# A change to a kernel

A Trainium2 kernel in raw Bass for eight cores. Each change is traced through the code before it is run; then its result is given, and at the end why.

## The inputs

From the reference program:

~~~python
D_MODEL = 1024
BATCH = 8
SEQ = 4096
DEPTH = 1
MIX_WIDTH = D_MODEL
ATT_HEAD_DIM = 64
ATT_HEADS = (MIX_WIDTH // 2) // ATT_HEAD_DIM
ATT_KV_HEADS = max(1, ATT_HEADS // 4)
ATT_GROUP = ATT_HEADS // ATT_KV_HEADS
ATT_SCALE = ATT_HEAD_DIM ** -0.5
WINDOW = 128
BLOCK = WINDOW
N_BUCKETS = 32
MAX_DISTANCE = 128
HG_DK = 128
HG_DV = 128
HG_HEADS = (MIX_WIDTH // 2) // HG_DV
CHUNK = 64
N_EXPERTS = 32
TOP_K = 4
D_FF = D_MODEL
SWIGLU_LIMIT = 7.0
SWIGLU_ALPHA = 1.702
EPS = 1e-5
ATT_Q = ATT_HEADS * ATT_HEAD_DIM
ATT_KV = ATT_KV_HEADS * ATT_HEAD_DIM
HG_K = HG_HEADS * HG_DK
HG_V = HG_HEADS * HG_DV
OUT_IN = ATT_Q + HG_V
IN_SIZES = (ATT_Q, ATT_KV, ATT_KV, HG_K, HG_K, HG_V, HG_V)
IN_COLS = sum(IN_SIZES)
IN_SPLITS = tuple(sum(IN_SIZES[:j + 1]) for j in range(len(IN_SIZES) - 1))
kernel_name = 'hymba_swa_sink_hgrn2_moe_adaln'
def setup_inputs(seed: int = 0) -> dict:
    key = jax.random.key(seed)
    ks = jax.random.split(key, 24)
    f32 = jnp.float32
    L = DEPTH
    def nrm(k, shape, scale):
        return scale * jax.random.normal(k, shape, f32)
    return {
        'x': nrm(ks[0], (BATCH, SEQ, D_MODEL), 1.0),
        'c': nrm(ks[1], (BATCH, D_MODEL), 1.0),
        'w_ada': nrm(ks[2], (L, D_MODEL, 6 * D_MODEL), 0.5 * D_MODEL ** -0.5),
        'b_ada': nrm(ks[3], (L, 6 * D_MODEL), 0.02),
        'g_mix': 1.0 + nrm(ks[4], (L, D_MODEL), 0.02),
        'w_in': nrm(ks[5], (L, D_MODEL, IN_COLS), D_MODEL ** -0.5),
        'b_in': nrm(ks[6], (L, IN_COLS), 0.02),
        'attn_sinks': nrm(ks[7], (L, ATT_HEADS), 0.5),
        'rel_bias': nrm(ks[8], (N_BUCKETS, ATT_HEADS), 0.5),
        'hg_lb': nrm(ks[9], (L + 1, HG_K), 1.0),
        'hg_norm_w': 1.0 + nrm(ks[10], (L, HG_DV), 0.02),
        'w_out': nrm(ks[11], (L, OUT_IN, D_MODEL), OUT_IN ** -0.5),
        'b_out': nrm(ks[12], (L, D_MODEL), 0.02),
        'g_ffn': 1.0 + nrm(ks[13], (L, D_MODEL), 0.02),
        'w_router': nrm(ks[14], (L, D_MODEL, N_EXPERTS), D_MODEL ** -0.5),
        'b_router': nrm(ks[15], (L, N_EXPERTS), 0.01),
        'w_gate_up': nrm(ks[16], (L, N_EXPERTS, D_MODEL, 2 * D_FF), D_MODEL ** -0.5),
        'b_gate_up': nrm(ks[17], (L, N_EXPERTS, 2 * D_FF), 0.02),
        'w_down': nrm(ks[18], (L, N_EXPERTS, D_FF, D_MODEL), D_FF ** -0.5),
        'b_down': nrm(ks[19], (L, N_EXPERTS, D_MODEL), 0.02),
        'g_final': 1.0 + nrm(ks[20], (D_MODEL,), 0.02),
    }
~~~

## The kernel

This version passes the check below. Parts that the changes do not touch are left out, as marked.

~~~python
import contextlib
import math
import numpy as np
import concourse.bass as bass
import concourse.mybir as mybir
from concourse.bass_utils import run_bass_kernel_spmd
F32 = mybir.dt.float32
BF16 = mybir.dt.bfloat16
AF = mybir.ActivationFunctionType
ALU = mybir.AluOpType
AX = mybir.AxisListType
D = 1024
NE = 32
EPS = 1e-5
ATT_SCALE = 64 ** -0.5
IN_COLS = 2816
NEG = -30000.0
PV_C, PV_GMIX, PV_GFFN, PV_BADA, PV_BIN, PV_BQ, PV_LB, PV_NW, PV_SINK, PV_BGU = 0, 8, 16, 24, 72, 94, 98, 106, 107, 111
NPV = PV_BGU + 512
TT = 256
STRIDE = 4096
NS = TT // 128
MAXT = 4 * 4096 // TT + NE // 2
I32 = mybir.dt.int32
# ... lines 25 to 27 left out
OP_NS = {"pe": 230, "act": 620, "dve": 700, "pool": 1270, "sp": 80}
LAT_NS = {"pe": 250, "act": 180, "dve": 120, "pool": 180, "sp": 0}
class Sched:
    STREAMS = ("pe", "act", "dve", "pool", "sp")
    def __init__(self):
        self.ops = {s: [] for s in self.STREAMS}
        self.last_write = {}
        self.readers = {}
        self.dma_counts = {}
        self.last_dma = {}
        self.recorded = []
    def add(self, stream, fn, r=(), w=(), dma=None, ns=None, lat=None, act_set=None):
        op = _Op()
        op.ns = ns if ns is not None else (950 if stream == "pool" and dma else OP_NS[stream])
        op.lat = lat if lat is not None else (4000 if dma else LAT_NS[stream])
        op.act_set, op.n = act_set, len(self.recorded)
        self.recorded.append(op)
        op.stream, op.fn, op.dma, op.sig, op.tok = stream, fn, dma is not None, False, None
        pr = [x for x in r if x.startswith("pb")]
        if pr:
            r = [x for x in r if not x.startswith("pb")]
            w = list(w) + pr
        deps = {}
        for x in r:
            d = self.last_write.get(x)
            if d is not None:
                deps[id(d)] = (d, True)
        for x in w:
            d = self.last_write.get(x)
            if d is not None and id(d) not in deps:
                deps[id(d)] = (d, False)
            for rd in self.readers.get(x, ()):
                if id(rd) not in deps:
                    deps[id(rd)] = (rd, False)
        op.deps = []
        op.after = [d for d, raw in deps.values()]
        op.chain = None
        if dma is not None:
            if dma in self.last_dma and id(self.last_dma[dma]) not in deps:
                op.chain = self.last_dma[dma]
            self.last_dma[dma] = op
        for d, raw in deps.values():
            if d.dma or d.stream != stream or op.dma:
                need = True
            else:
                need = stream != "pe"
            if need:
                op.deps.append(d)
                d.sig = True
        for x in r:
            self.readers.setdefault(x, []).append(op)
        for x in w:
            self.last_write[x] = op
            self.readers[x] = []
        if op.dma:
            c = self.dma_counts.get(dma, 0) + 16
            self.dma_counts[dma] = c
            op.tok = (("dma", dma), c)
        self.ops[stream].append(op)
        return op
    def hop(self, op, user):
        if user.chain is op or (user.stream == op.stream == "pe"):
            return 0
        return op.lat
    def links(self):
        before = [sorted({d.n for d in op.after} | ({op.chain.n} if op.chain is not None else set())) for op in self.recorded]
        users = [[] for _ in before]
        for i, ids in enumerate(before):
            for d in ids:
                users[d].append(i)
        return before, users
# ... lines 99 to 137 left out
    def order(self, rounds):
        ops = self.recorded
        before, users = self.links()
        def hop(i, u):
            return self.hop(ops[i], ops[u])
        path = [0] * len(ops)
        for i in range(len(ops) - 1, -1, -1):
            path[i] = ops[i].ns + max([hop(i, u) + path[u] for u in users[i]], default=0)
        best = None
        rank = [-x for x in path]
        for r in range(rounds):
            seq, end = self.place(before, users, hop, rank, True)
            if best is None or max(end) < best[0]:
                best = (max(end), seq)
            if r + 1 < rounds:
                _, back = self.place(users, before, lambda i, u: hop(u, i), [-x for x in end], False)
                rank = [-x for x in back]
        self.ops = {s: [ops[i] for i in best[1] if ops[i].stream == s] for s in self.STREAMS}
        return best[0]
    def emit(self, nc, es, tag):
        for s in self.STREAMS:
            c = 0
            for op in self.ops[s]:
                if not op.dma and op.sig:
                    c += 1
                    op.tok = (("eng", s), c)
        keys = [("eng", s) for s in self.STREAMS] + [("dma", k) for k in self.dma_counts]
        sems = {}
        for k in keys:
            sems[k] = es.enter_context(nc.semaphore("%s_%s_%s" % (tag, k[0], k[1])))
        with nc.Block() as block:
            sched = self
            def run_stream(s, eng):
                waited = {}
                for op in sched.ops[s]:
                    need = {}
                    for d in op.deps:
                        k, v = d.tok
                        if k[0] == "dma" and k[1].startswith("T:"):
                            v = sched.dma_counts[k[1]]
                        if need.get(k, 0) < v:
                            need[k] = v
                    for k, v in need.items():
                        if waited.get(k, 0) < v:
                            eng.wait_ge(sems[k], v)
                            waited[k] = v
                    ins = op.fn(eng)
                    if op.dma:
                        ins.then_inc(sems[op.tok[0]], 16)
                    elif op.sig:
                        ins.then_inc(sems[op.tok[0]], 1)
                if s == "sp":
                    for k, c in sched.dma_counts.items():
                        if waited.get(("dma", k), 0) < c:
                            eng.wait_ge(sems[("dma", k)], c)
            @block.tensor
            def _(e):
                run_stream("pe", e)
            @block.scalar
            def _(e):
                run_stream("act", e)
            @block.vector
            def _(e):
                run_stream("dve", e)
            @block.gpsimd
            def _(e):
                run_stream("pool", e)
            @block.sync
            def _(e):
                run_stream("sp", e)
def moe(nc, keep, WG0, WD0, gt2bc, AB, pv, identb, cnt, pad, w_gu, w_dn, hs, ys):
    with contextlib.ExitStack() as es:
        def sb(name, shape, dt=F32):
            return es.enter_context(nc.sbuf_tensor(name, list(shape), dt))
        def sem(name):
            return keep.enter_context(nc.semaphore("m_" + name))
        NW = 3
        WG = [WG0]
        WD = [WD0]
        for i in range(1, NW):
            WG.append(sb("WG%d" % i, [128, 8, 2 * D], BF16))
            WD.append(sb("WD%d" % i, [128, 8, D], BF16))
        hrow = sb("hrow", [128, NS, D], BF16)
        hTm = sb("hTm", [128, 8, TT], BF16)
        aTm = sb("aTm", [128, 8, TT], BF16)
        GB = sb("GB", [128, 2, TT])
        UB = sb("UB", [128, 3, TT])
        SB_ = sb("SB", [128, 2, TT])
        XB = sb("XB", [128, 2, TT])
        Y = sb("Y", [128, NS, D])
        ZT = sb("ZT", [128, D], BF16)
        PG = [es.enter_context(nc.psum_tensor("pg%d" % i, [128, 512], F32)) for i in range(2)]
        PT = [es.enter_context(nc.psum_tensor("pt%d" % i, [128, 4, TT], BF16)) for i in range(2)]
        PD = [es.enter_context(nc.psum_tensor("pd%d" % i, [128, 512], F32)) for i in range(2 * NS)]
        zr, hld, hfree, hTr, tr_, gur, guf, gr, sgr, dv, actr, dr, yr, yst, wf = [
            sem(n) for n in ("zr", "hld", "hfree", "hTr", "tr", "gur", "guf", "gr", "sgr", "dv", "actr", "dr", "yr", "yst", "wf")]
        wl, wd, fl = [[sem("%s%d" % (n, i)) for i in range(NW + 1)] for n in ("wl", "wd", "fl")]
        def take(e, s, n=1):
            e.wait_ge(s, n).then_inc(s, -n)
        def free(e, v):
            h = v.val
            if isinstance(h, bass.RegisterHandles):
                h = h.handles[0]
            e.free_register(h)
        def each_tile(e, regs, ex, body):
            for reg, c in zip(regs, (NE + ex, 2 * NE + ex)):
                e.reg_load(reg, cnt[0:1, c:c + 1])
            with e.If_ne(regs[0], 0):
                with e.Fori(0, regs[0]) as i:
                    body(NS)
                free(e, i)
            e.end_ifs()
            with e.If_ne(regs[1], 0):
                body(1)
            e.end_ifs()
        def counts(e):
            return e.alloc_register("nfull"), e.alloc_register("nhalf")
        with nc.Block() as block:
            @block.sync
            def _(e):
                regs = counts(e)
                row = e.alloc_register("row")
                def load(ns):
                    w = ns * 128
                    take(e, hfree)
                    v = e.snap(row, min_val=0, max_val=NE * STRIDE - w)
                    e.dma_start(out=hrow[:, 0:ns, :], in_=hs[bass.DynSlice(v, w), :].rearrange("(s p) c -> p s c", p=128)).then_inc(hld, 16)
                    vc = e.get_value_cache()
                    free(e, vc.lookup(v * D))
                    free(e, vc.lookup(v * D * 2))
                    free(e, v)
                    e.reg_add(row, row, w)
                e.wait_ge(zr, 1)
                for ex in range(NE):
                    e.wait_ge(fl[ex % (NW + 1)], 16 * (ex // (NW + 1) + 1))
                    e.reg_mov(row, ex * STRIDE)
                    each_tile(e, regs, ex, load)
                take(e, hfree)
                e.dma_start(out=hrow[:, 0, :], in_=hs[0:128, :]).then_inc(hld, 16)
            def transposes(e):
                take(e, hld, 16)
                for sub in range(NS):
                    for kc in range(8):
                        ins = e.transpose(out=PT[kc // 4][:, kc % 4, sub * 128:(sub + 1) * 128], in_=hrow[:, sub, kc * 128:(kc + 1) * 128], identity=identb[:, :])
                ins.then_inc(tr_, 1)
            @block.tensor
            def _(e):
                regs = counts(e)
                e.wait_ge(zr, 1)
                transposes(e)
                for ex in range(NE):
                    W, WDs = WG[ex % NW], WD[ex % NW]
                    def body(ns):
                        w = ns * 128
                        take(e, hTr)
                        for c in range(8):
                            take(e, guf)
                            for gu in range(2):
                                for kc in range(8):
                                    ins = e.matmul(PG[c % 2][:, gu * w:(gu + 1) * w], lhsT=W[:, kc, c * 256 + gu:c * 256 + 256:2], rhs=hTm[:, kc, 0:w],
                                                   start=(kc == 0), stop=(kc == 7))
                            ins.then_inc(gur, 1)
                        transposes(e)
                        for kc in range(8):
                            take(e, actr)
                            for sub in range(ns):
                                for dh in range(2):
                                    ins = e.matmul(PD[sub * 2 + dh][:, :], lhsT=aTm[:, kc, sub * 128:(sub + 1) * 128],
                                                   rhs=WDs[:, kc, dh * 512:(dh + 1) * 512], start=(kc == 0), stop=(kc == 7))
                        ins.then_inc(dr, 1)
                    loads = ex // NW + (1 if ex % NW else 0)
                    if loads:
                        e.wait_ge(wl[ex % NW], 64 * loads)
                        e.wait_ge(wd[ex % NW], 32 * loads)
                    each_tile(e, regs, ex, body)
            def evict_T(e):
                take(e, tr_)
                for kc in range(8):
                    ins = e.activation(out=hTm[:, kc, :], in_=PT[kc // 4][:, kc % 4, :], func=AF.Identity,
                                       scale=AB[:, 16 + kc:17 + kc], bias=AB[:, 24 + kc:25 + kc])
                ins.then_inc(hTr, 1)
                e.sem_inc(hfree, 1)
            @block.scalar
            def _(e):
                regs = counts(e)
                row = e.alloc_register("yrow")
                e.reg_mov(row, 0)
                e.sem_inc(hfree, 1)
                evict_T(e)
                def body(ns):
                    w = ns * 128
                    for c in range(8):
                        take(e, gr)
                        e.activation(out=SB_[:, c % 2, 0:w], in_=GB[:, c % 2, 0:w], func=AF.Sigmoid, scale=1.702).then_inc(sgr, 1)
                    evict_T(e)
                    take(e, yr)
                    v = e.snap(row, min_val=0, max_val=MAXT * TT - w)
                    e.dma_start(out=ys[bass.DynSlice(v, w), :].rearrange("(s p) c -> p s c", p=128), in_=Y[:, 0:ns, :]).then_inc(yst, 16)
                    vc = e.get_value_cache()
                    free(e, vc.lookup(v * D))
                    free(e, vc.lookup(v * D * 4))
                    free(e, v)
                    e.reg_add(row, row, w)
                for ex in range(NE):
                    each_tile(e, regs, ex, body)
                e.wait_ge(yst, 16)
            @block.vector
            def _(e):
                regs = counts(e)
                e.sem_inc(guf, 2)
                e.sem_inc(yst, 16)
                for ex in range(NE):
                    def body(ns):
                        w = ns * 128
                        def mul_sig(c):
                            take(e, sgr)
                            e.tensor_tensor(out=XB[:, c % 2, 0:w], in0=GB[:, c % 2, 0:w], in1=SB_[:, c % 2, 0:w], op=ALU.mult).then_inc(dv, 1)
                        def act_out(c):
                            take(e, dv)
                            e.scalar_tensor_tensor(out=aTm[:, c, 0:w], in0=UB[:, c % 3, 0:w], scalar=8.0, in1=XB[:, c % 2, 0:w],
                                                   op0=ALU.min, op1=ALU.mult).then_inc(actr, 1)
                        for c in range(8):
                            bc = PV_BGU + ex * 16 + c * 2
                            if c >= 2:
                                act_out(c - 2)
                            take(e, gur)
                            e.tensor_scalar(GB[:, c % 2, 0:w], PG[c % 2][:, 0:w], pv[:, bc:bc + 1], 7.0, op0=ALU.add, op1=ALU.min).then_inc(gr, 1)
                            e.tensor_scalar(UB[:, c % 3, 0:w], PG[c % 2][:, w:2 * w], pv[:, bc + 1:bc + 2], -6.0, op0=ALU.add, op1=ALU.max).then_inc(guf, 1)
                            if c >= 1:
                                mul_sig(c - 1)
                        mul_sig(7)
                        act_out(6)
                        act_out(7)
                        take(e, yst, 16)
                        take(e, dr)
                        for sub in range(ns):
                            for dh in range(2):
                                ins = e.tensor_tensor(out=Y[:, sub, dh * 512:(dh + 1) * 512], in0=PD[sub * 2 + dh][:, :],
                                                      in1=gt2bc[:, dh * 512:(dh + 1) * 512], op=ALU.mult)
                        ins.then_inc(yr, 1)
                    each_tile(e, regs, ex, body)
                    e.sem_inc(wf, 1)
            @block.gpsimd
            def _(e):
                def load_w(ex):
                    b = ex % NW
                    for q in range(4):
                        e.dma_start(out=WG[b][:, 2 * q:2 * q + 2, :],
                                    in_=w_gu[ex, q * 256:(q + 1) * 256, :].rearrange("(k p) n -> p k n", p=128)).then_inc(wl[b], 16)
                    for q in range(2):
                        e.dma_start(out=WD[b][:, 4 * q:4 * q + 4, :],
                                    in_=w_dn[ex, q * 512:(q + 1) * 512, :].rearrange("(k p) n -> p k n", p=128)).then_inc(wd[b], 16)
                e.memset(hrow[:, 1, :], 0.0)
                e.memset(ZT[:, :], 0.0).then_inc(zr, 1)
                def fill(ex):
                    e.indirect_dma_start(out=hs, out_offset=bass.IndirectOffsetOnAxis(ap=pad[:, ex:ex + 1], axis=0),
                                         in_=ZT[:, :], in_offset=None).then_inc(fl[ex % (NW + 1)], 16)
                e.wait_ge(zr, 1)
                fill(0)
                for ex in range(NE):
                    if ex >= NW:
                        e.wait_ge(wf, ex - NW + 1)
                    if ex:
                        load_w(ex)
                    if ex + 1 < NE:
                        fill(ex + 1)
def final(nc, keep, acc, ys, gfin, b_dn, cst, gt2bc, comb, W4a, IDa, POSa, adj, iota_e, out, SEQ):
    S = Sched()
    NB = 5
    NG = 5
    NT = SEQ // 128
    with contextlib.ExitStack() as es:
        def sb(name, shape, dt=F32):
            return es.enter_context(nc.sbuf_tensor(name, list(shape), dt))
        XF = sb("XF", [128, NB, D])
        G = sb("G", [128, NG * 4, D])
        OF = sb("OF", [128, 2, D])
        SQ = sb("SQf", [128, D], BF16)
        gfbc = sb("gfbc", [128, D])
        st = sb("st", [128, 3 * NB])
        OH = sb("OHf", [128, 4 * (NT - 1), NE])
        PF = sb("PF", [128, NT, 4])
        PI = sb("PI", [128, NT, 4], I32)
        bdn = sb("bdn", [32, D])
        idf = sb("idf", [128, 128])
        CT = sb("CTf", [32, 2, 128])
        PC = [es.enter_context(nc.psum_tensor("pc%d" % i, [128, 512], F32)) for i in range(2)]
        PF2 = [es.enter_context(nc.psum_tensor("pf%d" % i, [128, 512], F32)) for i in range(4)]
        S.add("sp", lambda e: e.dma_start(out=bdn[:, :], in_=b_dn), w=["bdn"], dma="bdn")
        S.add("sp", lambda e: e.dma_start(out=idf[:, :], in_=cst[:, 0:128]), w=["idf"], dma="idf")
        S.add("sp", lambda e: e.dma_start(out=gfbc[:, :], in_=gfin.partition_broadcast(128)), w=["gf"], dma="gf")
        def rows_of(t0, t1):
            n4 = 4 * (t1 - t0)
            oh = OH[:, 0:n4, :]
            ida, pf, pi, pos = [a[:, t0:t1, :].rearrange("p t k -> p (t k)") for a in (IDa, PF, PI, POSa)]
            pin = ["PI%d" % t for t in range(t0, t1)]
            S.add("dve", lambda e: e.tensor_tensor(out=oh, in0=iota_e.unsqueeze(1).to_broadcast([128, n4, NE]),
                                                   in1=ida.unsqueeze(2).to_broadcast([128, n4, NE]), op=ALU.is_equal), w=["OH"])
            S.add("dve", lambda e: e.tensor_tensor(out=oh, in0=oh, in1=adj[:, :].unsqueeze(1).to_broadcast([128, n4, NE]), op=ALU.mult),
                  r=["OH"], w=["OH"])
            S.add("dve", lambda e: e.tensor_reduce(out=pf, in_=oh, axis=AX.X, op=ALU.add), r=["OH"], w=["PF"])
            S.add("dve", lambda e: e.tensor_tensor(out=pi, in0=pf, in1=pos, op=ALU.add), r=["PF"], w=pin)
        def load(t):
            b = t % NB
            S.add("sp", lambda e: e.dma_start(out=XF[:, b, :], in_=acc[t * 128:(t + 1) * 128, :]), w=["X%d" % b], dma="x%d" % b)
        def gather(t):
            for k in range(4):
                gk = (t % NG) * 4 + k
                S.add("pool", lambda e, k=k, gk=gk: e.indirect_dma_start(out=G[:, gk, :], out_offset=None, in_=ys,
                                                                         in_offset=bass.IndirectOffsetOnAxis(ap=PI[:, t, k:k + 1], axis=0)),
                      r=["PI%d" % t], w=["G%d" % gk], dma="g%d" % gk)
        def bias(t):
            p = t % 2
            S.add("pe", lambda e: e.transpose(out=PC[p][0:32, 0:128], in_=comb[:, t, :], identity=idf[:, :]), r=["idf"], w=["pbc%d" % p])
            S.add("act", lambda e: e.copy(out=CT[:, p, :], in_=PC[p][0:32, 0:128]), r=["pbc%d" % p], w=["CT%d" % p])
            for dh in range(2):
                q = 2 * p + dh
                S.add("pe", lambda e, dh=dh, q=q: e.matmul(PF2[q][:, :], lhsT=CT[:, p, :], rhs=bdn[:, dh * 512:(dh + 1) * 512], start=True, stop=True),
                      r=["CT%d" % p, "bdn"], w=["pbf%d" % q])
        def combine(t):
# ... lines 458 to 463 left out
            for k in range(4):
                gk = (t % NG) * 4 + k
                S.add("dve", lambda e, k=k, gk=gk: e.scalar_tensor_tensor(out=XF[:, b, :], in0=G[:, gk, :], scalar=W4a[:, t, k:k + 1],
                                                                          in1=XF[:, b, :], op0=ALU.mult, op1=ALU.add),
                      r=["G%d" % gk, "X%d" % b], w=["X%d" % b])
            S.add("act", lambda e: e.activation(out=SQ[:, :], in_=XF[:, b, :], func=AF.Square, accum_out=ss), r=["X%d" % b], w=["SQ", "ss%d" % b])
            S.add("act", lambda e: e.activation(out=rs, in_=ss, func=AF.Ln, scale=1.0 / D, bias=EPS), r=["ss%d" % b], w=["rs%d" % b])
            S.add("act", lambda e: e.activation(out=rstd, in_=rs, func=AF.Exp, scale=-0.5), r=["rs%d" % b], w=["rt%d" % b])
        def finish(t):
            b, o = t % NB, t % 2
            rstd = st[:, 3 * b + 2:3 * b + 3]
            S.add("dve", lambda e: e.scalar_tensor_tensor(out=OF[:, o, :], in0=XF[:, b, :], scalar=rstd, in1=gfbc[:, :], op0=ALU.mult, op1=ALU.mult),
                  r=["X%d" % b, "rt%d" % b, "gf"], w=["O%d" % o])
            S.add("act", lambda e: e.dma_start(out=out[t * 128:(t + 1) * 128, :], in_=OF[:, o, :]), r=["O%d" % o], w=["out%d" % t], dma="o%d" % o)
        rows_of(0, 1)
        rows_of(1, NT)
        S.add("dve", lambda e: e.tensor_tensor(out=bdn[:, :], in0=bdn[:, :], in1=gt2bc[0:32, :], op=ALU.mult), r=["bdn"], w=["bdn"])
        for t in range(min(NB, NT)):
            load(t)
        for t in range(min(NG, NT)):
            gather(t)
        bias(0)
        for t in range(NT):
            if t + 1 < NT:
                bias(t + 1)
            combine(t)
            if t + NG < NT:
                gather(t + NG)
            if t >= 1:
                finish(t - 1)
                if t - 1 + NB < NT:
                    load(t - 1 + NB)
        finish(NT - 1)
        S.emit(nc, keep, "f")
def build(SEQ=4096):
    nc = bass.Bass("TRN2", target_bir_lowering=False)
    NGRP = SEQ // 1024
    def din(name, shape):
        return nc.dram_tensor(name, list(shape), F32, kind="ExternalInput").ap()
# ... lines 503 to 515 left out
    brt = din("brt", [1, NE])
    w_gu = din("w_gu", [NE, D, 2 * D])
    w_dn = din("w_dn", [NE, D, D])
    b_dn = din("b_dn", [NE, D])
    gfin = din("gfin", [1, D])
    out = nc.dram_tensor("out", [SEQ, D], F32, kind="ExternalOutput").ap()
    scr = nc.dram_tensor("scr", [8, 2, 256], F32, kind="Internal").ap()
    hs = nc.dram_tensor("hs", [NE * STRIDE, D], BF16, kind="Internal").ap()
    ys = nc.dram_tensor("ys", [MAXT * TT, D], F32, kind="Internal").ap()
    acc = nc.dram_tensor("acc", [SEQ, D], F32, kind="Internal").ap()
    S = Sched()
    lane_stack = []
    def A(stream, fn, r=(), w=(), dma=None, **kw):
        if lane_stack:
            lane_stack[-1].append((stream, fn, tuple(r), tuple(w), dma, kw))
        else:
            S.add(stream, fn, r=r, w=w, dma=dma, **kw)
    def record(*calls):
        lane_stack.append([])
        for f, *args in calls:
            f(*args)
        return lane_stack.pop()
    def weave(*lanes):
        lanes = [ln for ln in lanes if ln]
        pos = [0] * len(lanes)
        while True:
            live = [i for i in range(len(lanes)) if pos[i] < len(lanes[i])]
            if not live:
                break
            i = min(live, key=lambda j: pos[j] / len(lanes[j]))
            stream, fn, r, w, dm, kw = lanes[i][pos[i]]
            A(stream, fn, r=r, w=w, dma=dm, **kw)
            pos[i] += 1
    with contextlib.ExitStack() as keep, contextlib.ExitStack() as es:
        def sbk(name, shape, dt=F32):
            return keep.enter_context(nc.sbuf_tensor(name, list(shape), dt))
        def sb(name, shape, dt=F32):
            return es.enter_context(nc.sbuf_tensor(name, list(shape), dt))
        def psum(name, shape, dt=F32):
            return es.enter_context(nc.psum_tensor(name, list(shape), dt))
        NTOK = SEQ // 128
        NSL = SEQ // 512
        gt2bc = sbk("gt2bc", [128, D])
        pv = sbk("pv", [128, NPV])
        identb = sbk("identb", [128, 128], BF16)
        cnt = sbk("cnt", [1, 3 * NE], I32)
        W4a = sbk("W4a", [128, NTOK, 4])
        IDa = sbk("IDa", [128, NTOK, 4])
        POSa = sbk("POSa", [128, NTOK, 4])
        cst2t = sbk("cst2t", [128, 256])
        adj = sbk("adj", [128, NE])
        AB = sbk("AB", [128, 32])
        comb = sbk("comb", [128, NTOK, NE])
        pad = sbk("pad", [128, NE], I32)
        WG0 = sbk("WG0", [128, 8, 2 * D], BF16)
        WD0 = sbk("WD0", [128, 8, D], BF16)
        flat = WG0[:, :, :].rearrange("p a b -> p (a b)")
        HG = flat[:, 0:12288].bitcast(F32).rearrange("p (a b) -> p a b", b=512)
# ... lines 574 to 579 left out
        RING = 4
        Wd = sb("Wd", [128, 8, D], BF16)
        G2 = sb("G2", [128, 9, 512])
        AT = sb("AT", [128, 2, 512])
        den = sb("den", [128, 2, 256])
        PTb = sb("PTb", [128, 4, 512], BF16)
        BS = sb("BS", [128, 7, 512], BF16)
        XSb = sb("XSb", [128, 4, 512], BF16)
        E = sb("E", [128, 2, 8, 128])
# ... lines 589 to 609 left out
        KDT = sb("KDT", [128, 4, 128], BF16)
        state = sb("state", [128, 4, 128])
        ST = sb("ST", [128, 7, 128])
        statebf = sb("statebf", [128, 4, 128], BF16)
        SBF = sb("SBF", [128, 7, 128], BF16)
# ... lines 615 to 617 left out
        PB = [psum("pb%d" % i, [128, 512]) for i in range(7)]
        PBh = psum("pbh", [128, 1024], BF16)
        N0, N1, S0, AV, G0, G1, R0 = range(7)
        def pbn(i):
            return "pb%d" % i
        lbd, lb, oml, esink = sm[:, 8:12], sm[:, 12:16], sm[:, 16:20], sm[:, 20:24]
        def rings(n):
            c = [0]
            def nxt():
                c[0] += 1
                return (c[0] - 1) % n
            return nxt
# ... lines 630 to 633 left out
        def dma(eng, out_, in_, r=(), w=(), key=None, **kw):
            A(eng, lambda e: e.dma_start(out=out_, in_=in_), r=r, w=w, dma=key, **kw)
        def v3(ap, c=4):
            return ap.rearrange("p (c q) -> p c q", c=c)
        def lowp(fn):
            def g(e):
                with nc.allow_low_precision("sum of masked terms with one non-zero, or small integers"):
                    return fn(e)
            return g
        def hg(i):
            return HG[:, i, :]
        def g2(i):
            return G2[:, i, :]
        HGN = ["hg%d" % i for i in range(12)]
# ... lines 648 to 687 left out
        HIN = ["hiA0", "hiA1"]
# ... lines 689 to 767 left out
        def stats(xt, xres, junk, jres, col, tag):
            c0 = sm[:, col:col + 1]
            A("act", lambda e: e.activation(out=junk, in_=xt, func=AF.Square, accum_out=c0), r=xres, w=jres + ["ss" + tag], ns=1250)
            A("act", lambda e: e.activation(out=c0, in_=c0, func=AF.Ln, scale=1.0 / D, bias=EPS), r=["ss" + tag], w=["ss" + tag], ns=200, act_set="ex")
            A("act", lambda e: e.activation(out=c0, in_=c0, func=AF.Exp, scale=-0.5), r=["ss" + tag], w=["ss" + tag], ns=200, act_set="ex")
            return c0
        def load_w(blk):
            k = w_next()
            dma("pool", ring[:, k, :, :], w_in[:, blk * 256:(blk + 1) * 256].rearrange("(kc p) n -> p kc n", p=128), w=["ring%d" % k], key="ring%d" % k, lat=6000)
            return k
        def fm(k, c0, pb):
            for kc in range(8):
                A("pe", lambda e, kc=kc: e.matmul(PB[pb][:, :], lhsT=ring[:, k, kc, c0:c0 + 128], rhs=hT[:, kc, :], start=(kc == 0), stop=(kc == 7)),
                  r=["ring%d" % k] + ["hT%d" % t for t in range(2)], w=[pbn(pb)])
        def nbank():
            return (N0, N1)[nb_next()]
        def gbank():
            return (G0, G1)[gb_next()]
# ... lines 786 to 904 left out
        def halves(ap, BL):
            q = ap.rearrange("p (n j) -> p n j", j=BL)
            return q[:, :, BL // 2:BL], q[:, :, 0:BL // 2]
        def hgrn(s, h):
            p = s % 2
            slot = h
            QF, GS, SG = hg(slot), hg(4 + slot), hg(8 + slot)
# ... lines 912 to 1026 left out
        OH, OW, RK = rt[:, 64:192], rt[:, 192:320], rt[:, 320:352]
        I8, POSI = iu[:, 0:8], iu[:, 8:12]
        iota_e, ebase = cst2t[:, 128:160], cst2t[:, 160:192]
        def ke(ap):
            return ap.rearrange("p (k e) -> p k e", k=4)
        def ek(ap):
            return ap.rearrange("p (k e) -> p e k", k=4)
        def overk(ap):
            return ap.unsqueeze(1).to_broadcast([128, 4, NE])
        def overe(ap):
            return ap.unsqueeze(2).to_broadcast([128, 4, NE])
        def router(t):
# ... lines 1039 to 1070 left out
            A("dve", lambda e: e.tensor_copy(out=POSI, in_=POS), r=["POS"], w=["POSI"], ns=250)
            A("dve", lambda e: e.reduce_sum(out=SMC, in_=EX, axis=AX.X), r=["EX"], w=["SMC"], ns=150)
            A("dve", lambda e: e.reciprocal(out=SMC, in_=SMC), r=["SMC"], w=["SMC"], ns=160)
            A("dve", lambda e: e.tensor_scalar(W4, EX, SMC, None, op0=ALU.mult), r=["EX", "SMC"], w=["W4"], ns=230)
            A("dve", lambda e: e.tensor_tensor(out=ke(OW), in0=ke(OH), in1=overe(W4), op=ALU.mult), r=["OH", "W4"], w=["OW"], ns=330)
            A("dve", lambda e: e.tensor_reduce(out=cb, in_=ek(OW), axis=AX.X, op=ALU.add), r=["OW"], w=[cbn], ns=370)
            for k in range(4):
                A("pool", lambda e, k=k: e.indirect_dma_start(
                    out=hs, out_offset=bass.IndirectOffsetOnAxis(ap=POSI[:, k:k + 1], axis=0), in_=hx[:, b, :], in_offset=None),
                  r=[hxn, "POSI"], w=["hs_%d_%d" % (t, k)], dma="hx%d" % b, ns=1150)
        def routers(s):
            for i in range(4):
                router(s * 4 + i)
        def zeros(s):
            nz = (MAXT - 4 * SEQ // TT) // (NSL - 4)
            for j in range(4 * SEQ // TT + (s - 2) * nz, 4 * SEQ // TT + (s - 1) * nz):
                for q in range(NS):
                    dma("sp", ys[j * TT + q * 128:j * TT + (q + 1) * 128, :].rearrange("p (a c) -> p a c", c=128),
                        zt[:, :].unsqueeze(1).to_broadcast([128, 8, 128]), r=["zt", "kTm%d" % (s % 2)], key="zy%d" % s)
        def heads(s):
            for h in range(4):
                hgrn(s, h)
# ... lines 1093 to 1096 left out
        for s in range(NSL):
            lane_i = [(inproj, s, 1), (attention, s)]
            if s + 1 < NSL:
                lane_i += [(norm_in, s + 1), (qkv, s + 1), (inproj, s + 1, 0)]
            lane_r = [(zeros, s)] if 2 <= s < NSL - 2 else []
            if s > 0:
                lane_r += [(routers, s - 1)]
# ... lines 1104 to 1106 left out
        for q in range(4):
            dma("pool", WG0[:, 2 * q:2 * q + 2, :], w_gu[0, q * 256:(q + 1) * 256, :].rearrange("(k p) n -> p k n", p=128),
                w=HGN[4 * q:4 * q + 4] if q < 3 else ["hT0", "hT1"], key="wg%d" % q)
        for q in range(2):
            dma("pool", WD0[:, 4 * q:4 * q + 4, :], w_dn[0, q * 512:(q + 1) * 512, :].rearrange("(k p) n -> p k n", p=128),
                w=["ring%d" % (2 * q), "ring%d" % (2 * q + 1)], key="wd%d" % q)
        A("pe", lambda e: e.matmul(PB[R0][:, 0:NE], lhsT=onesb[:, :], rhs=selb[:, 1, :], start=True, stop=True), r=["onesb", "selsum"], w=[pbn(R0)])
        CN, NB, NH, NT, CU, P0, P1 = [x1[:, 1, j * NE:(j + 1) * NE] for j in range(7)]
        prow, spare = cst2t[:, 224:225], x1[:, 1, 7 * NE:7 * NE + 1]
        q3 = x1[:, 0, :].rearrange("p (e j) -> p e j", j=32)
        A("dve", lambda e: e.tensor_copy(out=CN, in_=PB[R0][:, 0:NE]), r=[pbn(R0)], w=["x1_1"])
        A("dve", lambda e: e.tensor_tensor(out=q3, in0=CN.unsqueeze(2).to_broadcast([128, NE, 32]),
                                           in1=cst2t[:, 192:224].unsqueeze(1).to_broadcast([128, NE, 32]), op=ALU.is_gt),
          r=["x1_1", "cst2"], w=["x1_0"])
        A("dve", lambda e: e.tensor_reduce(out=NT, in_=q3, axis=AX.X, op=ALU.add), r=["x1_0"], w=["x1_1"])
        A("dve", lambda e: e.tensor_reduce(out=NB, in_=q3[:, :, 1:32:2], axis=AX.X, op=ALU.add), r=["x1_0"], w=["x1_1"])
        A("dve", lambda e: e.scalar_tensor_tensor(out=NH, in0=NB, scalar=-2.0, in1=NT, op0=ALU.mult, op1=ALU.add), r=["x1_1"], w=["x1_1"])
        A("dve", lambda e: e.tensor_copy(out=cnt[:, :], in_=x1[0:1, 1, 0:3 * NE]), r=["x1_1"], w=["cnt"])
        A("dve", lambda e: e.tensor_tensor_scan(out=CU, data0=onesf[:, 0:NE], data1=NT, initial=0.0, op0=ALU.mult, op1=ALU.add),
          r=["x1_1", "onesf"], w=["x1_1"])
        A("dve", lambda e: e.tensor_tensor(out=CU, in0=CU, in1=NT, op=ALU.subtract), r=["x1_1"], w=["x1_1"])
        A("dve", lambda e: e.scalar_tensor_tensor(out=adj[:, :], in0=CU, scalar=128.0, in1=ebase, op0=ALU.mult, op1=ALU.subtract),
          r=["x1_1", "cst2"], w=["adj"])
        A("dve", lambda e: e.tensor_scalar(P1, CN, 4096.0, 4096.0, op0=ALU.is_lt, op1=ALU.mult), r=["x1_1"], w=["x1_1"])
        A("dve", lambda e: e.scalar_tensor_tensor(out=P1, in0=P1, scalar=-1.0, in1=ebase, op0=ALU.add, op1=ALU.add), r=["x1_1", "cst2"], w=["x1_1"])
        A("dve", lambda e: e.tensor_reduce(out=spare, in_=P1, axis=AX.X, op=ALU.max), r=["x1_1"], w=["x1_1"])
        A("dve", lambda e: e.tensor_scalar(P0, CN, prow, None, op0=ALU.add), r=["x1_1", "cst2"], w=["x1_1"])
        A("dve", lambda e: e.tensor_scalar(P1, P0, 4096.0, None, op0=ALU.is_lt), r=["x1_1"], w=["x1_1"])
        A("dve", lambda e: e.tensor_tensor(out=P0, in0=P0, in1=ebase, op=ALU.add), r=["x1_1", "cst2"], w=["x1_1"])
        A("dve", lambda e: e.tensor_scalar(P0, P0, spare, None, op0=ALU.subtract), r=["x1_1"], w=["x1_1"])
        A("dve", lambda e: e.tensor_tensor(out=P0, in0=P0, in1=P1, op=ALU.mult), r=["x1_1"], w=["x1_1"])
        A("dve", lambda e: e.tensor_scalar(pad[:, :], P0, spare, None, op0=ALU.add), r=["x1_1"], w=["pad"])
        S.order(12)
        S.emit(nc, keep, "a")
        es.close()
        moe(nc, keep, WG0, WD0, gt2bc, AB, pv, identb, cnt, pad, w_gu, w_dn, hs, ys)
        final(nc, keep, acc, ys, gfin, b_dn, cst, gt2bc, comb, W4a, IDa, POSa, adj, iota_e, out, SEQ)
    return nc
def _t5_bucket(dist):
    n = np.maximum(dist, 0)
    nf = np.maximum(n, 1).astype(np.float32)
    large = 16 + (np.log(nf / np.float32(16)) / np.float32(math.log(128 / 16)) * np.float32(16)).astype(np.int32)
    large = np.minimum(large, 31)
    return np.where(n < 16, n, large)
def _static_tables():
    oh = np.zeros((32, 2, 255), np.float32)
    neg = np.zeros((8, 2, 255), np.float32)
    for u in range(255):
        if u <= 127:
            oh[_t5_bucket(np.array(u)), 1, u] = 1.0
            neg[:, 0, u] = NEG
        else:
            oh[_t5_bucket(np.array(u - 127)), 0, u] = 1.0
            neg[:, 1, u] = NEG
    cst = np.zeros((128, 768), np.float32)
# ... lines 1162 to 1173 left out
    cst2[:, 192:224] = 128 * np.arange(32, dtype=np.float32)
    oh, neg = np.roll(oh, 127, axis=2), np.roll(neg, 127, axis=2)
    return oh.reshape(32, 510), neg.reshape(8, 510), cst, cst2
def _pack_pvec(b, c, g_mix, b_ada, b_in, g_ffn, hg_lb, hg_norm_w, attn_sinks, b_gate_up):
    pvv = np.zeros((128, NPV), np.float32)
# ... lines 1179 to 1190 left out
    pvv[64:128, PV_SINK:PV_SINK + 4] = attn_sinks[0][None, 4:8]
    pvv[:, PV_BGU:PV_BGU + 512] = b_gate_up[0].reshape(32, 8, 128, 2).transpose(2, 0, 1, 3).reshape(128, 512)
    return pvv
_NC_CACHE = {}
def run(inputs, SEQ=4096, cores=8):
    f = lambda a: np.ascontiguousarray(np.asarray(a, dtype=np.float32))
    x = f(inputs["x"])
    oh, neg, cst, cst2 = _static_tables()
    b_in = f(inputs["b_in"])
    rowsin = np.zeros((2, D), np.float32)
# ... lines 1201 to 1207 left out
    shared = dict(
        w_ada=f(inputs["w_ada"])[0], w_in=w_in, bada=f(inputs["b_ada"]), rowsin=rowsin, relb=f(inputs["rel_bias"]), ohb=oh, negb=neg, cst=cst, cst2=cst2,
        w_out=f(inputs["w_out"])[0], w_router=f(inputs["w_router"])[0], brt=f(inputs["b_router"]).reshape(1, NE),
        w_gu=f(inputs["w_gate_up"])[0], w_dn=f(inputs["w_down"])[0], b_dn=f(inputs["b_down"])[0], gfin=f(inputs["g_final"]).reshape(1, D))
    in_maps = []
    for b in range(cores):
# ... lines 1214 to 1222 left out
def kernel(**inputs):
    res = run(inputs, SEQ=4096, cores=8)
    return np.stack([np.asarray(r["out"], dtype=np.float32) for r in res.results], axis=0)
~~~

## The check

Each version is built for the chip and then run in the instruction-level simulator with its race detector on. The run must end, and the outputs must be finite and agree with the reference within bounds. A version can fail by a data race, a semaphore race, a deadlock, NaN or inf, wrong values, a read of memory that it has not written, or a refusal by the build. The simulator fills memory that was never written with NaN and refuses most reads of bytes that still belong to an earlier tile. The race detector takes semaphore waits and drains, with what follows from them, as order. Queue order serves between TensorE's matmuls and transposes, except in the row-tile case below; on another engine it does not order a compute instruction's write after an earlier compute instruction's read, whatever the distance. It also counts as data races, when nothing orders them, two engines on one PSUM bank and 32-partition quadrant, reads included; two matmuls from different row tiles of one tiling mode into one bank and quadrant; and two Pool instructions in which different Q7 cores both read or both write the same 16 partitions, the cores being counted from each operand's start partition. A wait on an engine's compute instruction covers its earlier compute instructions. Most reads of SBUF or PSUM bytes last written under another tensor's name are refused, padding included.

## Change 1, to the kernel above

~~~diff
--- before.py
+++ after.py
@@ -205,7 +205,7 @@
             @block.sync
             def _(e):
                 run_stream("sp", e)
-def moe(nc, keep, WG0, WD0, gt2bc, AB, pv, identb, cnt, pad, w_gu, w_dn, hs, ys):
+def moe(nc, keep, WG0, WD0, gt2bc, AB, pv, identb, cnt, pad, IDa, POSa, adj, iota_e, w_gu, w_dn, hs, ys):
     with contextlib.ExitStack() as es:
         def sb(name, shape, dt=F32):
             return es.enter_context(nc.sbuf_tensor(name, list(shape), dt))
@@ -224,13 +224,18 @@
         UB = sb("UB", [128, 3, TT])
         SB_ = sb("SB", [128, 2, TT])
         XB = sb("XB", [128, 2, TT])
+        XH = sb("XH", [128, 8, 128])
+        UH = sb("UH", [128, 8, 128])
+        GH, SH = [sb(n, [128, 4, 128]) for n in ("GH", "SH")]
+        OH = sb("OHm", [128, 32, NE])
+        PF = sb("PFm", [128, 32])
         Y = sb("Y", [128, NS, D])
         ZT = sb("ZT", [128, D], BF16)
         PG = [es.enter_context(nc.psum_tensor("pg%d" % i, [128, 512], F32)) for i in range(2)]
         PT = [es.enter_context(nc.psum_tensor("pt%d" % i, [128, 4, TT], BF16)) for i in range(2)]
         PD = [es.enter_context(nc.psum_tensor("pd%d" % i, [128, 512], F32)) for i in range(2 * NS)]
-        zr, hld, hfree, hTr, tr_, gur, guf, gr, sgr, dv, actr, dr, yr, yst, wf = [
-            sem(n) for n in ("zr", "hld", "hfree", "hTr", "tr", "gur", "guf", "gr", "sgr", "dv", "actr", "dr", "yr", "yst", "wf")]
+        zr, hld, hfree, hTr, tr_, gur, guf, gr, sgr, dv, actr, dr, yr, yst, wf, sgh, dvh, rw = [
+            sem(n) for n in ("zr", "hld", "hfree", "hTr", "tr", "gur", "guf", "gr", "sgr", "dv", "actr", "dr", "yr", "yst", "wf", "sgh", "dvh", "rw")]
         wl, wd, fl = [[sem("%s%d" % (n, i)) for i in range(NW + 1)] for n in ("wl", "wd", "fl")]
         def take(e, s, n=1):
             e.wait_ge(s, n).then_inc(s, -n)
@@ -328,7 +333,10 @@
                     w = ns * 128
                     for c in range(8):
                         take(e, gr)
-                        e.activation(out=SB_[:, c % 2, 0:w], in_=GB[:, c % 2, 0:w], func=AF.Sigmoid, scale=1.702).then_inc(sgr, 1)
+                        if ns == 1:
+                            e.activation(out=SH[:, c % 4, :], in_=GH[:, c % 4, :], func=AF.Sigmoid, scale=1.702).then_inc(sgh, 1)
+                        else:
+                            e.activation(out=SB_[:, c % 2, 0:w], in_=GB[:, c % 2, 0:w], func=AF.Sigmoid, scale=1.702).then_inc(sgr, 1)
                     evict_T(e)
                     take(e, yr)
                     v = e.snap(row, min_val=0, max_val=MAXT * TT - w)
@@ -346,6 +354,19 @@
                 regs = counts(e)
                 e.sem_inc(guf, 2)
                 e.sem_inc(yst, 16)
+                done = 0
+                for t0 in range(0, POSa.shape[1], 8):
+                    ida, pos = [x[:, t0:t0 + 8, :].rearrange("p t k -> p (t k)") for x in (IDa, POSa)]
+                    e.wait_ge(rw, done)
+                    e.tensor_tensor(out=OH[:, :, :], in0=iota_e.unsqueeze(1).to_broadcast([128, 32, NE]),
+                                    in1=ida.unsqueeze(2).to_broadcast([128, 32, NE]), op=ALU.is_equal).then_inc(rw, 1)
+                    e.wait_ge(rw, done + 1)
+                    e.tensor_tensor(out=OH[:, :, :], in0=OH[:, :, :], in1=adj[:, :].unsqueeze(1).to_broadcast([128, 32, NE]), op=ALU.mult).then_inc(rw, 1)
+                    e.wait_ge(rw, done + 2)
+                    e.tensor_reduce(out=PF[:, :], in_=OH[:, :, :], axis=AX.X, op=ALU.add).then_inc(rw, 1)
+                    e.wait_ge(rw, done + 3)
+                    e.tensor_tensor(out=pos.bitcast(I32), in0=PF[:, :], in1=pos, op=ALU.add).then_inc(rw, 1)
+                    done += 4
                 for ex in range(NE):
                     def body(ns):
                         w = ns * 128
@@ -356,18 +377,33 @@
                             take(e, dv)
                             e.scalar_tensor_tensor(out=aTm[:, c, 0:w], in0=UB[:, c % 3, 0:w], scalar=8.0, in1=XB[:, c % 2, 0:w],
                                                    op0=ALU.min, op1=ALU.mult).then_inc(actr, 1)
-                        for c in range(8):
-                            bc = PV_BGU + ex * 16 + c * 2
-                            if c >= 2:
-                                act_out(c - 2)
-                            take(e, gur)
-                            e.tensor_scalar(GB[:, c % 2, 0:w], PG[c % 2][:, 0:w], pv[:, bc:bc + 1], 7.0, op0=ALU.add, op1=ALU.min).then_inc(gr, 1)
-                            e.tensor_scalar(UB[:, c % 3, 0:w], PG[c % 2][:, w:2 * w], pv[:, bc + 1:bc + 2], -6.0, op0=ALU.add, op1=ALU.max).then_inc(guf, 1)
-                            if c >= 1:
-                                mul_sig(c - 1)
-                        mul_sig(7)
-                        act_out(6)
-                        act_out(7)
+                        def half_out(c):
+                            take(e, dvh)
+                            e.scalar_tensor_tensor(out=aTm[:, c, 0:w], in0=UH[:, c, :], scalar=8.0, in1=XH[:, c, :],
+                                                   op0=ALU.min, op1=ALU.mult).then_inc(actr, 1)
+                        if ns == 1:
+                            for c in range(8):
+                                bc = PV_BGU + ex * 16 + c * 2
+                                if c >= 3:
+                                    half_out(c - 3)
+                                take(e, gur)
+                                e.tensor_scalar(GH[:, c % 4, :], PG[c % 2][:, 0:w], pv[:, bc:bc + 1], 7.0, op0=ALU.add, op1=ALU.min).then_inc(gr, 1)
+                                e.tensor_scalar(UH[:, c, :], PG[c % 2][:, w:2 * w], pv[:, bc + 1:bc + 2], -6.0, op0=ALU.add, op1=ALU.max).then_inc(guf, 1)
+                            for c in range(5, 8):
+                                half_out(c)
+                        else:
+                            for c in range(8):
+                                bc = PV_BGU + ex * 16 + c * 2
+                                if c >= 2:
+                                    act_out(c - 2)
+                                take(e, gur)
+                                e.tensor_scalar(GB[:, c % 2, 0:w], PG[c % 2][:, 0:w], pv[:, bc:bc + 1], 7.0, op0=ALU.add, op1=ALU.min).then_inc(gr, 1)
+                                e.tensor_scalar(UB[:, c % 3, 0:w], PG[c % 2][:, w:2 * w], pv[:, bc + 1:bc + 2], -6.0, op0=ALU.add, op1=ALU.max).then_inc(guf, 1)
+                                if c >= 1:
+                                    mul_sig(c - 1)
+                            mul_sig(7)
+                            act_out(6)
+                            act_out(7)
                         take(e, yst, 16)
                         take(e, dr)
                         for sub in range(ns):
@@ -389,6 +425,14 @@
                                     in_=w_dn[ex, q * 512:(q + 1) * 512, :].rearrange("(k p) n -> p k n", p=128)).then_inc(wd[b], 16)
                 e.memset(hrow[:, 1, :], 0.0)
                 e.memset(ZT[:, :], 0.0).then_inc(zr, 1)
+                nh = e.alloc_register("nhalf")
+                def halves_of(ex):
+                    e.reg_load(nh, cnt[0:1, 2 * NE + ex:2 * NE + ex + 1])
+                    with e.If_ne(nh, 0):
+                        for c in range(8):
+                            take(e, sgh)
+                            e.tensor_tensor(out=XH[:, c, :], in0=GH[:, c % 4, :], in1=SH[:, c % 4, :], op=ALU.mult).then_inc(dvh, 1)
+                    e.end_ifs()
                 def fill(ex):
                     e.indirect_dma_start(out=hs, out_offset=bass.IndirectOffsetOnAxis(ap=pad[:, ex:ex + 1], axis=0),
                                          in_=ZT[:, :], in_offset=None).then_inc(fl[ex % (NW + 1)], 16)
@@ -401,6 +445,10 @@
                         load_w(ex)
                     if ex + 1 < NE:
                         fill(ex + 1)
+                    if ex >= NW - 1:
+                        halves_of(ex - NW + 1)
+                for ex in range(NE - NW + 1, NE):
+                    halves_of(ex)
 def final(nc, keep, acc, ys, gfin, b_dn, cst, gt2bc, comb, W4a, IDa, POSa, adj, iota_e, out, SEQ):
     S = Sched()
     NB = 5
@@ -415,9 +463,7 @@
         SQ = sb("SQf", [128, D], BF16)
         gfbc = sb("gfbc", [128, D])
         st = sb("st", [128, 3 * NB])
-        OH = sb("OHf", [128, 4 * (NT - 1), NE])
-        PF = sb("PF", [128, NT, 4])
-        PI = sb("PI", [128, NT, 4], I32)
+        PI = POSa[:, :, :].bitcast(I32)
         bdn = sb("bdn", [32, D])
         idf = sb("idf", [128, 128])
         CT = sb("CTf", [32, 2, 128])
@@ -426,17 +472,6 @@
         S.add("sp", lambda e: e.dma_start(out=bdn[:, :], in_=b_dn), w=["bdn"], dma="bdn")
         S.add("sp", lambda e: e.dma_start(out=idf[:, :], in_=cst[:, 0:128]), w=["idf"], dma="idf")
         S.add("sp", lambda e: e.dma_start(out=gfbc[:, :], in_=gfin.partition_broadcast(128)), w=["gf"], dma="gf")
-        def rows_of(t0, t1):
-            n4 = 4 * (t1 - t0)
-            oh = OH[:, 0:n4, :]
-            ida, pf, pi, pos = [a[:, t0:t1, :].rearrange("p t k -> p (t k)") for a in (IDa, PF, PI, POSa)]
-            pin = ["PI%d" % t for t in range(t0, t1)]
-            S.add("dve", lambda e: e.tensor_tensor(out=oh, in0=iota_e.unsqueeze(1).to_broadcast([128, n4, NE]),
-                                                   in1=ida.unsqueeze(2).to_broadcast([128, n4, NE]), op=ALU.is_equal), w=["OH"])
-            S.add("dve", lambda e: e.tensor_tensor(out=oh, in0=oh, in1=adj[:, :].unsqueeze(1).to_broadcast([128, n4, NE]), op=ALU.mult),
-                  r=["OH"], w=["OH"])
-            S.add("dve", lambda e: e.tensor_reduce(out=pf, in_=oh, axis=AX.X, op=ALU.add), r=["OH"], w=["PF"])
-            S.add("dve", lambda e: e.tensor_tensor(out=pi, in0=pf, in1=pos, op=ALU.add), r=["PF"], w=pin)
         def load(t):
             b = t % NB
             S.add("sp", lambda e: e.dma_start(out=XF[:, b, :], in_=acc[t * 128:(t + 1) * 128, :]), w=["X%d" % b], dma="x%d" % b)
@@ -445,7 +480,7 @@
                 gk = (t % NG) * 4 + k
                 S.add("pool", lambda e, k=k, gk=gk: e.indirect_dma_start(out=G[:, gk, :], out_offset=None, in_=ys,
                                                                          in_offset=bass.IndirectOffsetOnAxis(ap=PI[:, t, k:k + 1], axis=0)),
-                      r=["PI%d" % t], w=["G%d" % gk], dma="g%d" % gk)
+                      w=["G%d" % gk], dma="g%d" % gk)
         def bias(t):
             p = t % 2
             S.add("pe", lambda e: e.transpose(out=PC[p][0:32, 0:128], in_=comb[:, t, :], identity=idf[:, :]), r=["idf"], w=["pbc%d" % p])
@@ -475,8 +510,6 @@
             S.add("dve", lambda e: e.scalar_tensor_tensor(out=OF[:, o, :], in0=XF[:, b, :], scalar=rstd, in1=gfbc[:, :], op0=ALU.mult, op1=ALU.mult),
                   r=["X%d" % b, "rt%d" % b, "gf"], w=["O%d" % o])
             S.add("act", lambda e: e.dma_start(out=out[t * 128:(t + 1) * 128, :], in_=OF[:, o, :]), r=["O%d" % o], w=["out%d" % t], dma="o%d" % o)
-        rows_of(0, 1)
-        rows_of(1, NT)
         S.add("dve", lambda e: e.tensor_tensor(out=bdn[:, :], in0=bdn[:, :], in1=gt2bc[0:32, :], op=ALU.mult), r=["bdn"], w=["bdn"])
         for t in range(min(NB, NT)):
             load(t)
@@ -1139,7 +1172,7 @@
         S.order(12)
         S.emit(nc, keep, "a")
         es.close()
-        moe(nc, keep, WG0, WD0, gt2bc, AB, pv, identb, cnt, pad, w_gu, w_dn, hs, ys)
+        moe(nc, keep, WG0, WD0, gt2bc, AB, pv, identb, cnt, pad, IDa, POSa, adj, iota_e, w_gu, w_dn, hs, ys)
         final(nc, keep, acc, ys, gfin, b_dn, cst, gt2bc, comb, W4a, IDa, POSa, adj, iota_e, out, SEQ)
     return nc
 def _t5_bucket(dist):
~~~

### Trace

1. Hunks in order.
- `moe` signature: gains IDa, POSa, adj, iota_e.
- Buffers: XH, UH [128,8,128], GH, SH [128,4,128], OHm [128,32,32], PFm [128,32], all fp32. Semaphores sgh, dvh, rw.
- ACT `body`: at ns == 1, the sigmoid goes GH→SH and signals sgh.
- DVE prologue: row numbers in groups of 8 token tiles, into POSa viewed as int32.
- DVE `body`: a half-tile path with GH ring 4, UH slot c and `half_out`. The full path is unchanged.
- Pool: `halves_of(ex)` multiplies GH by SH into XH.
- `final`: OHf, PF, PI and `rows_of` go. PI becomes a view of POSa, and the gather loses its `r=["PI.."]`.
- `build`: the call passes the new arguments.

2. Space in bytes per partition. Kept tensors: gt2bc 4096, pv 623·4 = 2492, identb 256, cnt 384, three token tables 1536, cst2t 1024, adj 128, AB 128, comb 4096, pad 128, WG0 and WD0 49152; sum 63420. In `moe`: two more weight pairs 98304, and the old work buffers 12288 + 9216 + 8192 + 2048 = 31744. New: 4096 + 4096 + 2048 + 2048 + 4096 + 128 = 16512. The total is 209980. The Trainium skill's SBUF page leaves about 208 KiB, so about 2,800 remain. It fits on the printed tensors.

3. DVE prologue. Trip 0: the compare waits rw ≥ 0 and signals 1, the multiply waits 1, the reduce waits 2, the add waits 3 and signals 4. Trip 1 starts with rw ≥ 4, so the OHm rewrite follows the earlier reads. With 32 token tiles there are 4 trips, ending at rw = 16. Only DVE increments rw, in step with its own waits. The add reads each fp32 POSa element and writes the same 4 bytes as int32. The next group touches other columns.

4. Does `final` read POSa written and under the right name? PI is a view of POSa itself, and the writer is the DVE add in the earlier `nc.Block`. The removed dependency was inside `final`, between DVE and Pool. The producer now lies in the previous block, just as gt2bc, ys and adj came to `final` from earlier blocks. Also, PE and ACT cannot finish `moe` without DVE going past the adds. Nothing printed shows a fault.

5. Pool operands: GH, SH and XH are SBUF fp32 on 128 partitions, with no PSUM. Each Q7 core keeps its native 16 partitions. Pool reads cnt from the first phase. The multiply is legal.

6. Could Pool deadlock with the weight loads? At ex = 2 Pool does load_w(2), fill(3), halves_of(0). At ex = 3 it waits wf ≥ 1, which needs expert 0 finished on DVE; its halves were served one trip earlier. At ex = 4 it waits wf ≥ 2, with halves_of(1) served at ex = 3. The last loop trip, 31, serves 29; the tail serves 30 and 31. All 32 are served once. Expert 0's last tile needs the next rows for `transposes`, and fill(1) was issued at ex = 0; further fills run ahead of the halves too. No cycle.

7. Counts for one half tile: gr 8 up (GH) and 8 taken by ACT; sgh 8 up and 8 taken by Pool; dvh 8 up and 8 taken by DVE (five in the loop for c = 3..7, three after it); actr 8; guf 8. ACT's test `ns == 1` matches Pool's `If_ne(nh, 0)` on the same count. Each of sgh and dvh has one producer engine and one consumer.

8. GH ring. GH[0] is rewritten at c = 4. Before that, c = 3 took dvh(0) and c = 4 took dvh(1). dvh(0) is Pool's multiply of GH[0], itself after sgh(0), ACT's read. At c = 7, GH[3] is rewritten after dvh(3) and dvh(4) were taken. Ordered.

9. SH ring. ACT writes SH[0] again at c = 4 after gr(4), which DVE signals after taking dvh(1), so Pool's read of SH[0] is over. Ordered as well.

10. UH and XH across tiles. The half_outs signal actr; PE takes all eight, then signals dr, and DVE takes dr before the next body. The next UH writes follow the old reads, and the next XH writes follow through gr and sgh. The same path protects aTm.

11. Is UH[c] complete when `half_out(c)` reads it? The writer is `tensor_scalar(UH[:, c, :], ...).then_inc(guf, 1)`, on the same DVE. It is issued after the GH[c] write, which carries gr. The reader waits only `take(e, dvh)`. dvh(c) follows sgh(c), which follows gr(c), which is GH[c]. A completed GH[c] covers earlier DVE instructions, and UH[c] is the one after it. Another path must be found.

12. The path through guf: two credits at the start, so PE chunk c needs the UH[c-2] signal. Taking gur(2) therefore proves UH[0]. half_out(0) at c = 3 comes after gur(2): ordered. half_out(2) at c = 5 comes after gur(4): ordered. half_out(4) at c = 7 comes after gur(6): ordered. half_out(5), after the loop, comes after gur(7), which proves UH[5]: ordered.

13. half_out(6): dvh(6) proves GH[6] and earlier; gur(7) proves UH[5]. UH[6] was issued after GH[6]. No chunk 8 exists in this tile to bring back its guf. Uncovered.

14. half_out(7): dvh(7) proves GH[7], hence UH[6] and earlier. UH[7] was issued right after GH[7], and its guf goes to PE's next tile. The half_outs between signal only actr, and the dr take comes later. Uncovered.

15. Did the replaced route close this? There `mul_sig(6)` and `mul_sig(7)` were DVE instructions issued after UB[7], carrying dv; act_out(6) and act_out(7) took dv, which covered all earlier DVE work, UB[7] included. Moving the multiply to Pool removed that cover.

16. Does DVE order a read after its own write? The Trainium skill's VectorE page says the per-instruction DRAIN does not make a same-engine read-after-write safe. It measured stale reads for adjacent instructions, and one intervening instruction removed them, so values may well be right here. The detector, however, takes only waits and drains as order outside TensorE, and neither stands between these pairs.

17. Is the path reached? It runs for each expert with an odd number of 128-row tiles (NH = NT − 2·NB). With 32 experts sharing 16384 assignments some will be odd. Router lines are left out, but the count arithmetic is printed.

18. Weighing: space, ring reuse, Pool order and the row numbers close. The one fault is the unordered UH[6] and UH[7] write-then-read on VectorE, present on every schedule with a half tile. The forecast is a data race report at the first half tile.

Verdict before the run: it fails with a data race (chance of passing: 10 in 100).

### Result

The version failed with a data race.

~~~text
RaceCondition: Single-core race (core 0)
READ(UH) without proper synchronization with prior op WRITE(UH) which is DVE instruction #1980, but this READ is only synchronized with DVE instructions through #1979.
Prior Instruction I-32283 : DVE TensorScalarPtr out=[dt.float32@UH_set+768:[[1024, 128], [1, 128]]] in=[dt.float32@pg0_set+128:[[512, 128], [1, 128]], dt.float32@pv_set+156:[[623, 128], [1, 1]], -6] op0=AluOpType.add reverse0=False op1=AluOpType.max reverse1=False apply_transpose=False is_tensor_scalar_addr=False is_scalar_tensor_tensor=False is_tensor_tensor_scan=False negate_second_output=False  update:S[m_guf]++1
Current Instruction I-32292 : DVE TensorScalarPtr out=[dt.bfloat16@aTm_set+1536:[[2048, 128], [1, 128]]] in=[dt.float32@UH_set+768:[[1024, 128], [1, 128]], 8, dt.float32@XH_set+768:[[1024, 128], [1, 128]]] op0=AluOpType.min reverse0=False op1=AluOpType.mult reverse1=False apply_transpose=False is_tensor_scalar_addr=False is_scalar_tensor_tensor=True is_tensor_tensor_scan=False negate_second_output=False  update:S[m_actr]++1
~~~

## Trying a fix

Step 13 found this: offset 768 is UH[6] (6 · 128), whose `tensor_scalar` is DVE #1980 with `m_guf`. The reader is `half_out(6)`, ordered only through #1979, the GH[6] write. Step 14's UH[7] has the same gap; one wait after UH[7] closes both.

~~~diff
--- before.py
+++ after.py
@@ -389,5 +389,11 @@
                                 take(e, gur)
                                 e.tensor_scalar(GH[:, c % 4, :], PG[c % 2][:, 0:w], pv[:, bc:bc + 1], 7.0, op0=ALU.add, op1=ALU.min).then_inc(gr, 1)
-                                e.tensor_scalar(UH[:, c, :], PG[c % 2][:, w:2 * w], pv[:, bc + 1:bc + 2], -6.0, op0=ALU.add, op1=ALU.max).then_inc(guf, 1)
+                                ins = e.tensor_scalar(UH[:, c, :], PG[c % 2][:, w:2 * w], pv[:, bc + 1:bc + 2], -6.0, op0=ALU.add, op1=ALU.max)
+                                if c < 7:
+                                    ins.then_inc(guf, 1)
+                                else:
+                                    ins.then_inc(dv, 1)
+                                    take(e, dv)
+                                    e.sem_inc(guf, 1)
                             for c in range(5, 8):
                                 half_out(c)
~~~

Taking `dv` after UH[7] covers all earlier VectorE writes, UH[6] included, before `half_out(5)` to `half_out(7)`. Full tiles leave `dv` at zero, with eight up and eight taken, so reuse keeps the counts. `guf` still gains eight per half tile, the last after both reads of its PG bank. The risk is the explicit `sem_inc` as a release, which `wf` already uses, or a later fault that the first report hid. Chance of passing: 85 in 100.

The patched version passed the check.

The pass confirms that one `take(e, dv)` after the UH[7] write orders the reads of UH[6] and UH[7], and that the reused `dv` and the explicit `guf` increment balance; the patched version was not run on a chip. It cures the fault. Once per half tile VectorE now waits out UH[7] before `half_out(5)`; the last `guf` follows UH[7] as before, now through an explicit increment. The printed lines show no other place to mend.

## Why change 1 failed

The rule that decides the case is the checker's: outside TensorE, only waits and drains, with what follows from them, are order. `take(e, dvh)` in `half_out(c)` reaches back to the GH[c] write that carries `gr`, one instruction short of UH[c]; the `guf` credits make that up for c up to 5, but no chunks 8 and 9 exist in this tile to return those of UH[6] and UH[7]. Before the change, `mul_sig(6)` and `mul_sig(7)` ran on VectorE after UB[7] and carried `dv`, which covered it.

On a chip, `half_out(4)`, GH[7], UH[7] and `half_out(5)` lie between UH[6]'s write and its read. The Trainium skill's VectorE page measured that one intervening DVE op removes the stale read, so harm is unlikely (not run): a checker objection.

The trace in hindsight. The forecast was right, and step 13 decided it. Recounted: 63420 + 98304 + 31744 + 16512 = 209980, leaving about 2,800; `rw` ends at 16; the tail serves experts 30 and 31. The patched version adds no tensor, so its pass settles the doubts on space, on POSa's int32 view across blocks (step 4 had no printed line for block-end order) and on Pool's `halves_of` order. Step 14's second fault, UH[7], is not named by the message and was not run alone; the same `take(e, dv)` covers it. Step 16 says that no wait stands between these pairs; `take(e, dvh)` does stand there, but it does not cover the UH write. Step 17 expected odd tile counts without the router lines; the `pv` offset 156 = 111 + 32 + 13 in the message, expert 2 at c = 6, confirms one.

To carry over. When a multiply is moved from VectorE to another engine, check each later VectorE read of a VectorE-written buffer: the returned semaphore covers only instructions up to the one that started the chain, and credits that close early trips may be missing for the last ones.
